# A change to a kernel

A Trainium2 kernel in Tile for eight cores. Each change is traced through the code before it is run; then its result is given, and at the end why.

## The inputs

From the reference program:

~~~python
D_MODEL = 1024
BATCH = 1
SEQ = 512
DEPTH = 1
CHUNK = 64
Q_BLOCK = 128
HEAD_DIM = 64
ROT_DIM = HEAD_DIM // 4
ROPE_THETA = 500000.0
RMS_EPS = 1e-6
A_HEADS = 4
A_QK_DIM = HEAD_DIM
A_V_DIM = 2 * HEAD_DIM
A_WIDTH = A_HEADS * A_V_DIM
B_HEADS = 8
B_QK_DIM = HEAD_DIM
B_LATENT = 128
B_OUT_DIM = HEAD_DIM
B_WIDTH = B_HEADS * B_OUT_DIM
IDX_HEADS = 8
IDX_DIM = 64
IDX_TOPK_MAX = 256
MIX_WIDTH = A_WIDTH + B_WIDTH
IN_SIZES = (A_HEADS * A_QK_DIM, A_HEADS * A_QK_DIM, A_HEADS * A_QK_DIM, A_HEADS * A_QK_DIM,
            A_HEADS * A_V_DIM,
            B_HEADS * B_QK_DIM, B_QK_DIM, B_LATENT, IDX_HEADS * IDX_DIM, IDX_DIM, IDX_HEADS)
N_IN = sum(IN_SIZES)
N_EXPERTS = 32
TOP_K = 4
D_FF = D_MODEL
SWIGLU_LIMIT = 7.0
SWIGLU_ALPHA = 1.702
EXPERT_BLOCK = 256
kernel_name = "hybrid_diffattn_dsa_moe_block"
_drawn_inputs = setup_float32
def setup_float32(seed: int = 0) -> dict:
    key = jax.random.key(0)
    ks = jax.random.split(key, 24)
    def nrm(k, shape, scale):
        return jax.random.normal(k, shape, jnp.float32) * scale
    D = D_MODEL
    return {
        "x": nrm(ks[0], (BATCH, SEQ, D), 1.0),
        "c": nrm(ks[1], (BATCH, D), 1.0),
        "norm1_g": 1.0 + nrm(ks[2], (DEPTH, D), 0.02),
        "norm2_g": 1.0 + nrm(ks[3], (DEPTH, D), 0.02),
        "w_ada": nrm(ks[4], (DEPTH, D, 6 * D), D ** -0.5),
        "b_ada": nrm(ks[5], (DEPTH, 6 * D), 0.02),
        "w_in": nrm(ks[6], (DEPTH, D, N_IN), D ** -0.5),
        "w_out": nrm(ks[7], (DEPTH, MIX_WIDTH, D), MIX_WIDTH ** -0.5),
        "a_q_norm_g": 1.0 + nrm(ks[8], (DEPTH, A_QK_DIM), 0.02),
        "a_k_norm_g": 1.0 + nrm(ks[9], (DEPTH, A_QK_DIM), 0.02),
        "a_lambda": nrm(ks[10], (DEPTH, 4, A_QK_DIM), 0.1),
        "a_sub_g": 1.0 + nrm(ks[11], (DEPTH, A_V_DIM), 0.02),
        "b_q_norm_g": 1.0 + nrm(ks[12], (DEPTH, B_QK_DIM), 0.02),
        "b_k_norm_g": 1.0 + nrm(ks[13], (DEPTH, B_QK_DIM), 0.02),
        "b_kv_norm_g": 1.0 + nrm(ks[14], (DEPTH, B_LATENT), 0.02),
        "b_w_uv": nrm(ks[15], (DEPTH, B_HEADS, B_LATENT, B_OUT_DIM), B_LATENT ** -0.5),
        "router_w": nrm(ks[16], (DEPTH, D, N_EXPERTS), D ** -0.5),
        "router_b": nrm(ks[17], (DEPTH, N_EXPERTS), 0.01),
        "w_gate": nrm(ks[18], (DEPTH, N_EXPERTS, D, D_FF), D ** -0.5),
        "b_gate": nrm(ks[19], (DEPTH, N_EXPERTS, D_FF), 0.01),
        "w_up": nrm(ks[20], (DEPTH, N_EXPERTS, D, D_FF), D ** -0.5),
        "b_up": nrm(ks[21], (DEPTH, N_EXPERTS, D_FF), 0.01),
        "w_down": nrm(ks[22], (DEPTH, N_EXPERTS, D_FF, D), D_FF ** -0.5),
        "b_down": nrm(ks[23], (DEPTH, N_EXPERTS, D), 0.01),
    }
def setup_float32(seed=0):
    import zlib
    import numpy as np
    out = dict(_drawn_inputs(seed))
    spreads = {}
    factors = {'a_q_norm_g': 5.706,
     'a_k_norm_g': 6.586,
     'b_q_norm_g': 8.0,
     'b_k_norm_g': 8.0,
     'b_kv_norm_g': 4.006,
     'router_b': 3.878,
     'b_gate': 28.45,
     'b_up': 35.23,
     'b_down': 31.874,
     'norm2_g': 2.901,
     'a_sub_g': 6.411}
    for name, (base, spread) in spreads.items():
        noise = np.random.default_rng([zlib.crc32(name.encode()), seed]).standard_normal(out[name].shape)
        drawn = base * np.exp(spread * noise) if base else spread * noise
        out[name] = __import__('jax').numpy.asarray(drawn.astype(out[name].dtype))
    for name, factor in factors.items():
        out[name] = (out[name] * factor).astype(out[name].dtype)
    return out
def setup_inputs():
    return {k: jnp.asarray(v).astype(jnp.bfloat16) for k, v in setup_float32(0).items()}
~~~

## The kernel

This version passes the check below. Parts that the changes do not touch are left out, as marked.

~~~python
import math
import numpy as np
import ml_dtypes
import concourse.bass as bass
import concourse.tile as tile
from concourse import mybir
BF = mybir.dt.bfloat16
F16 = mybir.dt.float16
F32 = mybir.dt.float32
I32 = mybir.dt.int32
AF = mybir.ActivationFunctionType
OP = mybir.AluOpType
AX = mybir.AxisListType
GROUPS = [list(range(8))]
EPS = 1e-6
NEG = -1.0e9
def input_shard_spec():
    s8 = ("core_a", "core_b", "hbm")
    return {
        "x": (None, s8, None),
        "w_ada": (None, None, s8),
        "b_ada": (None, s8),
# ... lines 23 to 29 left out
def _consts():
# ... lines 31 to 35 left out
    ctab = np.ones((8, 128, 64), np.float32)
    stab = np.zeros((8, 128, 64), np.float32)
    for p in range(128):
        if d[p] < 16:
            i = d[p] % 8
            sg = -1.0 if d[p] < 8 else 1.0
            ctab[:, p, :] = cos[:, i].reshape(8, 64)
            stab[:, p, :] = sg * sin[:, i].reshape(8, 64)
    mcol = np.zeros((8, 128, 4), np.float32)
    sel = np.zeros((8, 128, 4), np.float32)
    mrow = np.zeros((8, 512), np.float32)
    for c in range(8):
        for kb in range(4):
            for p in range(128):
                mcol[c, p, kb] = 0.0 if 2 * kb + p // 64 <= c else NEG
        mrow[c] = np.where(np.arange(512) // 64 <= c, 0.0, NEG)
        for j in range(4):
            sel[c, 4 * c + j, j] = 1.0
    ident = np.eye(128, dtype=np.float32)
    pc = np.concatenate([ctab, stab, mcol, sel, np.broadcast_to(ident, (8, 128, 128))], axis=2).reshape(8 * 128, 264)
    rot = np.zeros((128, 128), np.float32)
    blk = np.zeros((128, 128), np.float32)
    for h in range(2):
        blk[64 * h:64 * h + 64, 64 * h:64 * h + 64] = 1.0
        for i in range(8):
            rot[64 * h + i, 64 * h + 8 + i] = 1.0
            rot[64 * h + 8 + i, 64 * h + i] = 1.0
    upper = np.triu(np.ones((128, 128), np.float32), 1)
    rep = np.concatenate([np.eye(64), np.eye(64)], 1)
    rep = np.concatenate([rep, rep], 0).astype(np.float32)
    c16 = np.concatenate([ident, rot], 1).astype(np.float16)
    cbf = np.concatenate([ident, blk, upper, rep], 1).astype(ml_dtypes.bfloat16)
    return pc.astype(np.float32), mrow.astype(ml_dtypes.bfloat16), c16, cbf
def kernel(tc, ins, outs):
    nc = tc.nc
# ... lines 71 to 75 left out
    c16d = nc.inline_tensor(c16n, "cst_sixteen")
    rotd = nc.inline_tensor(c16n[:, 128:256].astype(np.float32), "cst_rotf")
    cbfd = nc.inline_tensor(cbfn, "cst_brain")
    V, S, T, P, Y = nc.vector, nc.scalar, nc.tensor, nc.gpsimd, nc.sync
    mm = T.matmul
    def bc(ap, n):
        return ap.unsqueeze(2).to_broadcast([ap.shape[0], ap.shape[1], n])
    def bm(ap, n):
        return ap.unsqueeze(1).to_broadcast([ap.shape[0], n, ap.shape[1]])
    def allgather(dst, src, pattern):
        with tc.collective(replica_groups=GROUPS, shared_outs=[dst], sems=1) as cc:
            (r,) = cc.sems
            cc.remote_dma_broadcast_einops(dst, src, remote_sem=r, repeat=pattern)
            trig = cc.last_trigger
            cc.wait_inc(r, 16, acquire=[dst])
        return trig
    def alltoall(dst, src, pattern):
        with tc.collective(replica_groups=GROUPS, shared_outs=[dst], sems=1) as cc:
            (r,) = cc.sems
            cc.remote_dma_broadcast_einops(dst, src, remote_sem=r, rearrange=pattern)
            cc.wait_inc(r, 16, acquire=[dst])
    ENG = mybir.EngineType
    SYNC = mybir.DependencyInfo(mybir.DependencyClass.Sync, mybir.DependencyReason.DATA)
    def after(load, other):
        tc.add_manual_dep(load.ins, other.ins.name, SYNC, reason="the send goes first")
    RING = 12
    with tc.sbuf_pool(name="cst", bufs=1) as cp, tc.sbuf_pool(name="ring", bufs=RING) as rp, \
            tc.psum_pool(name="ps", bufs=8) as pp, tc.sbuf_pool(name="late", bufs=1) as pl:
        def bank(dt=F32, n=512):
            return pp.tile([128, n], dt, name="bank", tag="bank")
        def view(ps, n):
            return ps[:, 0:64 * n].rearrange("p (c t) -> p c t", t=64)
        def unit():
            return rp.tile([128, 8, 512], BF, name="u", tag="u")
        pid = Y.partition_id()
        pc = cp.tile([128, 264], F32, name="pc")
        mrow = cp.tile([1, 512], BF, name="mrow")
        c16 = cp.tile([128, 256], F16, name="c16")
        cbf = cp.tile([128, 512], BF, name="cbf")
        id16, rot16 = c16[:, 0:128], c16[:, 128:256]
        idb, blkb, upb, repb = cbf[:, 0:128], cbf[:, 128:256], cbf[:, 256:384], cbf[:, 384:512]
        ctab, stab, mcol, sel, idf = pc[:, 0:64], pc[:, 64:128], pc[:, 128:132], pc[:, 132:136], pc[:, 136:264]
        onesb = cp.tile([128, 128], BF, name="onesb")
        epst = cp.tile([128, 1], F32, name="epst")
        modall = cp.tile([128, 8, 6], F32, name="modall")
        ebias = cp.tile([128, 96], F32, name="ebias")
        x1T = cp.tile([128, 8, 64], F32, name="x1T")
        md = modall[:].rearrange("p r f -> p (r f)")
        hall = cp.tile([128, 8, 8, 64], BF, name="hall")
        gall = cp.tile([32, 8, 64], F32, name="gall")
        h2 = pl.tile([128, 8, 64], F32, name="h2")
        h2h = pl.tile([128, 8, 64], F16, name="h2h")
        h2l = pl.tile([128, 8, 64], F16, name="h2l")
        h2b = pl.tile([128, 8, 64], BF, name="h2b")
        lgs = pl.tile([64, 4, 32], F32, name="lgs")
        v8r = pl.tile([64, 8], F32, name="v8r")
        nm = pl.tile([64, 4], F32, name="nm")
        gown = pl.tile([32, 64], F32, name="gown")
        rows2 = pl.tile([96, 128], BF, name="rows2")
        rotf = cp.tile([128, 128], F32, name="rotf")
        rw = pl.tile([128, 8, 32], BF, name="rw")
        rb = pl.tile([1, 32], BF, name="rb")
        dum = pl.tile([128, 1], F32, name="dum")
        dall = pl.tile([128, 8, 1], F32, name="dall")
        def rsq(dst, src, inv_n, tmp):
            S.activation(tmp, src, AF.Ln, bias=epst[:src.shape[0], :], scale=inv_n)
            S.activation(dst, tmp, AF.Exp, scale=-0.5)
# ... lines 143 to 147 left out
        def gu(e):
            for hf in range(2):
                order.append(("g", e, hf))
                order.append(("u", e, hf))
        def dn(e):
            for hf in range(2):
                order.append(("d", e, hf))
# ... lines 155 to 158 left out
        dn(3)
        def load_unit(dep=None):
            kind, e, hf = key = order.pop(0)
            u = unit()
            src = {"g": wgv, "u": wuvv, "d": wdv}[kind]
            i = Y.dma_start(out=u[:], in_=src[e, :, :, 512 * hf:512 * hf + 512])
            if dep is not None:
                after(i, dep)
            units[key] = u
        wrk = {ENG.PE, ENG.Activation, ENG.DVE, ENG.SP}
        with tc.manual_schedule(engines=wrk), tc.sbuf_pool(name="pa", bufs=1) as pa, tc.sbuf_pool(name="pw", bufs=1) as pw:
            xt = pa.tile([64, 1024], BF, name="xt")
            rowc = pa.tile([8, 128], BF, name="rowc")
            rows1 = pa.tile([22, 128], BF, name="rows1")
            rows3 = pa.tile([6, 128], BF, name="rows3")
            wuv = pa.tile([128, 8, 64], BF, name="wuv")
            lamv = pa.tile([128, 256], BF, name="lamv")
            def rowsof(ap, n):
                return ap.rearrange("o (r q) -> (o r) q", q=n)
            S.preload_act_table_set("natural_log_exp_and_others")
# ... lines 179 to 185 left out
            def adav(k):
                u = ada[0 if k < 4 else 1][:].rearrange("p a b -> p (a b)")
                return u[:, (k % 4) * 768:(k % 4) * 768 + 768]
            def ldada(g_):
                Y.dma_start(out=ada[g_][:].rearrange("p a b -> p (a b)")[:, 0:3072].rearrange("p (k n) -> p k n", n=768),
                            in_=wav[:, 4 * g_:4 * g_ + 4, :])
# ... lines 192 to 203 left out
            P.dma_start(out=rows3[5:6, :], in_=ins["b_kv_norm_g"])
            wv_ = ins["w_in"][0].rearrange("(k p) n -> p k n", p=128)
            def ld(dst, lo, hi, dep=None):
                i = Y.dma_start(out=dst, in_=wv_[:, :, lo:hi])
                if dep is not None:
                    after(i, dep)
            um, uiq, uak, uav, uaq, ubq = (unit() for _ in range(6))
            ld(um[:, :, 64:136], 2752, 2824)
            ld(um[:, :, 200:392], 2048, 2240)
            Y.dma_start(out=mrow[:], in_=mrd[bass.ds(pid, 1), :])
            tp = bank(BF)
            T.transpose(tp[:, 0:8], rowc[:], idb[0:8, 0:8])
            csl = pa.tile([128, 8], F32, name="csl")
            sl = pa.tile([128, 8], F32, name="sl")
            sl2 = pa.tile([128, 8], F32, name="sl2")
            shl = pa.tile([128, 8, 2], F16, name="shl")
            V.tensor_copy(csl[:], tp[:, 0:8])
            S.activation(sl[:], tp[:, 0:8], AF.Exp, scale=-1.0)
            V.tensor_scalar(sl[:], sl[:], 1.0, None, OP.add)
            V.reciprocal(sl[:], sl[:])
            V.tensor_tensor(sl2[:], sl[:], csl[:], OP.mult)
# ... lines 225 to 229 left out
            scr = pa.tile([64, 1024], BF, name="scr")
            ssx = pa.tile([64, 1], F32, name="ssx")
            rx = pa.tile([64, 4], F32, name="rx")
# ... lines 233 to 239 left out
            xr = pa.tile([64, 1024], F32, name="xr")
# ... lines 241 to 246 left out
            cols = cp.tile([128, 28], F32, name="cols")
            n1g, n2g, bada = cols[:, 0:8], cols[:, 8:16], cols[:, 16:22]
            tp = bank(BF)
            T.transpose(tp[:, 0:22], rows1[:], idb[0:22, 0:22])
            V.tensor_copy(cols[:, 0:22], tp[:, 0:22])
            mown = pa.tile([128, 6], F32, name="mown")
            V.tensor_reduce(mown[:], mpv, AX.X, OP.add)
            V.tensor_tensor(mown[:], mown[:], bada, OP.add)
            allgather(dall[:], dum[:], "R p f -> S p R f")
            tr_mod = allgather(modall[:], mown[:], "R p f -> S p R f")
            xrp = [bank(), bank()]
            for k in range(8):
                T.transpose(xrp[k // 4][:, 64 * (k % 4):64 * (k % 4) + 64], xr[:, 128 * k:128 * k + 128], idf[0:64, 0:64])
            S.copy(x1T[:].rearrange("p k t -> p (k t)"), xtp[:, 0:512])
            ld(uiq[:], 2240, 2752, tr_mod)
            ld(uak[:], 512, 1024, tr_mod)
            Y.dma_start(out=c16[:], in_=c16d[:, :])
            ld(uav[:], 1024, 1536, tr_mod)
            tp = bank(BF)
            T.transpose(tp[:, 0:6], rows3[:], idb[0:6, 0:6])
            V.tensor_copy(cols[:, 22:28], tp[:, 0:6])
            P.tensor_copy(um[:, :, 136:200], um[:, :, 200:264])
            after(P.dma_start(out=lamv[:], in_=ins["a_lambda"].rearrange("o a b -> o (a b)").to_broadcast([128, 256])), tr_mod)
            after(P.dma_start(out=rw[:], in_=ins["router_w"][0].rearrange("(k p) n -> p k n", p=128)), tr_mod)
            P.dma_start(out=rb[:], in_=ins["router_b"])
            gq = pa.tile([128, 4], F32, name="gq")
            V.tensor_scalar(gq[:], cols[:, 22:26], 0.125, None, OP.mult)
            gsub = pa.tile([128, 1], F32, name="gsub")
            V.tensor_scalar(gsub[:], cols[:, 26:27], 0.8, None, OP.mult)
            gkv = cols[:, 27:28]
            idf2 = pa.tile([128, 64], F32, name="idf2")
            V.tensor_copy(idf2[:], repb[:, 0:64])
            ikp = pa.tile([128, 2, 64], F16, name="ikp")
            qih = pa.tile([128, 4, 128], F16, name="qih")
            qil = pa.tile([128, 4, 128], F16, name="qil")
            qbd = pa.tile([128, 8, 128], F16, name="qbd")
            qbl = pa.tile([128, 8, 128], F16, name="qbl")
            P.memset(qbl[:], 0.0)
            P.memset(qih[:], 0.0)
            P.memset(qil[:], 0.0)
            P.memset(qbd[:], 0.0)
            ikall = pa.tile([128, 2, 8, 64], F16, name="ikall")
            kvall = pa.tile([128, 15, 8, 64], F16, name="kvall")
            kvp = pa.tile([128, 15, 64], F16, name="kvp")
            g1c = pa.tile([128, 8], F32, name="g1c")
            V.scalar_tensor_tensor(g1c[:], md[:, 8:16], 1.0, n1g, OP.add, OP.mult)
            hT = [pa.tile([128, 4, 64], F32, name="hT%d" % i) for i in range(2)]
            hhi = [pa.tile([128, 4, 64], F16, name="hhi%d" % i) for i in range(2)]
            hlo = [pa.tile([128, 4, 64], F16, name="hlo%d" % i) for i in range(2)]
            for k in range(4):
                S.activation(hT[1][:, k, :], xrp[1][:, 64 * k:64 * k + 64], AF.Identity, bias=md[:, 4 + k:5 + k], scale=g1c[:, 4 + k:5 + k])
            V.tensor_tensor(hT[0][:], view(xrp[0], 4), bc(g1c[:, 0:4], 64), OP.mult)
            V.tensor_tensor(hT[0][:], hT[0][:], bc(md[:, 0:4], 64), OP.add)
            V.tensor_copy(hhi[0][:], hT[0][:])
            V.tensor_tensor(hlo[0][:], hT[0][:], hhi[0][:], OP.subtract)
            S.copy(hhi[1][:], hT[1][:])
            V.tensor_tensor(hlo[1][:], hT[1][:], hhi[1][:], OP.subtract)
            V.tensor_copy(um[:, :, 0:64], um[:, :, 64:128])
            blkf = pa.tile([128, 128], F32, name="blkf")
            V.tensor_copy(blkf[:], blkb)
            def proj(dst, w, col, m, hs):
                n = len(hs) * 8
                i = 0
                for h in hs:
                    for k in range(8):
                        mm(dst, lhsT=w[:, k, col:col + m], rhs=h[k // 4][:, k % 4, :], start=(i == 0), stop=(i == n - 1))
                        i += 1
            def ropemm(raw, nch):
                rp_ = bank()
                mm(rp_[:, 0:nch * 64], lhsT=rotf[:], rhs=raw, start=True, stop=True)
                return view(rp_, nch)
            def sbuf(ps, nch, eng=None):
                raw = pw.tile([128, nch, 64], F32, name="raw%d" % nch)
                S.copy(raw[:], view(ps, nch))
                return raw[:]
            def sumsq(ps, nch, ones, dt=F32):
                sq = pw.tile([128, 8, 64], dt, name="sq%d" % (dt == F32))
                S.activation(sq[:, 0:nch], ps, AF.Square)
                ss = bank()
                mm(ss[:, 0:nch * 64], lhsT=ones, rhs=sq[:, 0:nch], start=True, stop=True)
                return view(ss, nch)
            def rstd(ssv, nch, inv_n):
                ln = pw.tile([128, 8, 64], F32, name="ln")
                rs = pw.tile([128, 8, 64], F32, name="rs")
                rsq(rs[:, 0:nch], ssv, inv_n, ln[:, 0:nch])
                return rs
            both = (hhi, hlo)
            pik, piq = bank(), bank()
            proj(pik[:, 0:64], um, 0, 128, both)
            raw = sbuf(pik, 1)
            for c in range(2):
                proj(view(piq, 4)[:, c, :], uiq, 128 * c, 128, both)
            rpi = ropemm(raw, 1)
            i1 = pa.tile([128, 64], F32, name="i1")
            i2 = pa.tile([128, 64], F32, name="i2")
            V.tensor_tensor(i1[:], raw[:, 0, :], ctab, OP.mult)
            V.tensor_tensor(i2[:], rpi[:, 0, :], stab, OP.mult)
            V.tensor_tensor(i1[:], i1[:], i2[:], OP.add)
            V.tensor_copy(ikp[:, 0, :], i1[:])
            V.tensor_tensor(ikp[:, 1, :], i1[:], ikp[:, 0, :], OP.subtract)
            tr_ik = allgather(ikall[:], ikp[:], "R p a t -> S p a R t")
            ld(uaq[:], 0, 512, tr_ik)
            ld(ubq[:], 1536, 2048, tr_ik)
            uo = [unit(), unit()]
            wov = ins["w_out"][0].rearrange("(k p) n -> p k n", p=128)
            for i in range(2):
                Y.dma_start(out=uo[i][:], in_=wov[:, :, 512 * i:512 * i + 512])
            for c in range(2, 4):
                proj(view(piq, 4)[:, c, :], uiq, 128 * c, 128, both)
            raw4 = sbuf(piq, 4)
            iwp = bank()
            for hf in range(2):
                i = 0
                for k in range(8):
                    for h in both:
                        mm(iwp[64 * hf:64 * hf + 64, 0:8], lhsT=h[k // 4][:, k % 4, :], rhs=um[:, k, 128:136], start=(i == 0), stop=(i == 15))
                        i += 1
            rpq = ropemm(raw4, 4)
            psk, psv = bank(), bank()
            pskv, psvv = view(psk, 5), view(psv, 5)
# ... lines 367 to 369 left out
            t1 = pw.tile([128, 8, 64], F32, name="t1")
            t2 = pw.tile([128, 8, 64], F32, name="t2")
# ... lines 372 to 374 left out
            for hf in range(2):
                pr, cr = slice(64 * hf, 64 * hf + 64), slice(64 * hf, 64 * hf + 64)
                S.copy(qih[pr, :, cr], t1[pr, 0:4, :])
                V.tensor_tensor(qil[pr, :, cr], t1[pr, 0:4, :], qih[pr, :, cr], OP.subtract)
            wsel = pa.tile([128, 4], F32, name="wsel")
            iwsc = (8 ** -0.5) * (64 ** -0.5)
# ... lines 381 to 383 left out
            wdg = pa.tile([128, 4, 64], F32, name="wdg")
            V.tensor_tensor(wdg[:], bm(idf2[:], 4), bc(wsel[:], 64), OP.mult)
            sps = bank()
            rels = {}
            def sc_qk(j):
                ps = bank()
                for i, (a, b) in enumerate(((qih, 0), (qih, 1), (qil, 0))):
                    mm(ps[:], lhsT=a[:, j, :], rhs=ikall[:, b], start=(i == 0), stop=(i == 2))
                rels[j] = pw.tile([128, 512], F32, name="rel%d" % (j % 2))
                S.activation(rels[j][:], ps[:], AF.Relu)
            def sc_w(j):
                mm(sps[0:64, :], lhsT=wdg[:, j, :], rhs=rels[j][:], start=False, stop=(j == 3))
            mm(sps[0:64, :], lhsT=onesb[0:1, 0:64], rhs=mrow[:], start=True, stop=False)
            ssk = sumsq(pskv, 5, blkf[:])
            sc_qk(0)
            rs = rstd(ssk, 5, 1.0 / 64)
            kn = pw.tile([128, 8, 64], F32, name="kn")
            V.scalar_tensor_tensor(kn[:, 0:4], pskv[:, 0:4], cols[:, 23:24], rs[:, 0:4], OP.mult, OP.mult)
            V.scalar_tensor_tensor(kn[:, 4:5], pskv[:, 4:5], cols[:, 25:26], rs[:, 4:5], OP.mult, OP.mult)
            sc_qk(1)
            sc_w(0)
            sc_qk(2)
            sc_w(1)
            sc_qk(3)
            sc_w(2)
            sc_w(3)
            sc0 = pa.tile([64, 512], F32, name="sc0")
            S.copy(sc0[:], sps[0:64, :])
            rpk = ropemm(kn[:, 0:5], 5)
            proj(psvv[:, 4, :], um, 264, 128, (hhi,))
            for c in range(4):
                proj(psvv[:, c, :], uav, 128 * c, 128, (hhi,))
            t1 = pw.tile([128, 8, 64], F32, name="t1")
            t2 = pw.tile([128, 8, 64], F32, name="t2")
            V.tensor_tensor(t1[:, 0:5], kn[:, 0:5], bm(ctab, 5), OP.mult)
            V.tensor_tensor(t2[:, 0:5], rpk, bm(stab, 5), OP.mult)
            V.tensor_tensor(t1[:, 0:5], t1[:, 0:5], t2[:, 0:5], OP.add)
            S.copy(kvp[:, 0:5, :], t1[:, 0:5])
            V.tensor_tensor(kvp[:, 10:15, :], t1[:, 0:5], kvp[:, 0:5, :], OP.subtract)
            ssl = sumsq(psvv[:, 4:5, :], 1, onesb[:], BF)
            rs = rstd(ssl, 1, 1.0 / 128)
            V.tensor_tensor(kvp[:, 9:10, :], psvv[:, 4:5, :], rs[:, 0:1], OP.mult)
            S.copy(kvp[:, 5:9, :], psvv[:, 0:4, :])
            tr_kv = allgather(kvall[:], kvp[:], "R p a t -> S p a R t")
            after(P.dma_start(out=wuv[:], in_=ins["b_w_uv"][0].rearrange("h c d -> c h d")), tr_kv)
            for i, n_ in enumerate(("b_gate", "b_up", "b_down")):
                P.dma_start(out=rows2[32 * i:32 * i + 32, :], in_=ins[n_][0].rearrange("e (f q) -> (e f) q", q=128))
            for _ in range(RING - 2):
                load_unit(tr_kv)
            wka = pa.tile([64, 512], F32, name="wka")
            wkb = pa.tile([64, 512], F32, name="wkb")
            selb = pa.tile([64, 512], BF, name="selb")
            def topk():
                cur = sps[0:64, :]
                for r in range(16):
                    v8 = pw.tile([64, 8], F32, name="v8")
                    V.max(v8[:], cur)
                    yield
                    nxt = wka if r % 2 == 0 else wkb
                    V.match_replace(nxt[:], v8[:], cur, -3.0e38)
                    cur = nxt[:]
                    yield
                V.tensor_tensor(wka[:], cur, sc0[:], OP.is_equal)
                V.tensor_scalar(selb[:], wka[:], NEG, None, OP.mult)
            tk = topk()
            def step(n):
                for _ in range(n):
                    next(tk, None)
            def qproj(u):
                ps = bank()
                psq = view(ps, 4)
                for c in range(4):
                    proj(psq[:, c, :], u, 128 * c, 128, both)
                ssq = sumsq(psq, 4, blkf[:])
                return psq, rstd(ssq, 4, 1.0 / 64)
            def qfin(half, gi, psq, rs):
                kn = pw.tile([128, 8, 64], F32, name="kn")
                V.scalar_tensor_tensor(kn[:, 0:4], psq, gq[:, gi:gi + 1], rs[:, 0:4], OP.mult, OP.mult)
                rpv = ropemm(kn[:, 0:4], 4)
                t1 = pw.tile([128, 8, 64], F32, name="t1")
                t2 = pw.tile([128, 8, 64], F32, name="t2")
# ... lines 465 to 472 left out
            lp = pa.tile([128, 2, 64], F32, name="lp")
            l2 = pa.tile([128, 2], F32, name="l2")
            neglam = pa.tile([128, 1], F32, name="neglam")
# ... lines 476 to 482 left out
            step(2)
            V.tensor_tensor(neglam[:], l2[:, 1:2], l2[:, 0:1], OP.subtract)
            V.tensor_scalar(neglam[:], neglam[:], -0.2, None, OP.add)
            vtok = pa.tile([128, 4, 640], F16, name="vtok")
            mx = pa.tile([128, 8], F32, name="mx")
            sm = pa.tile([128, 8], F32, name="sm")
            rc = pa.tile([128, 8], F32, name="rc")
            dg = pa.tile([128, 8, 128], F16, name="dg")
            pj = {}
            def vtokens(kb):
                tp = bank(F16, 1024)
                for c in range(5):
                    T.transpose(tp[:, 128 * c:128 * c + 128], kvall[:, 5 + c, 2 * kb:2 * kb + 2, :], id16)
                S.copy(vtok[:, kb, :], tp[:, 0:640])
            def scores(j):
                ps = bank()
                kc = min(j, 4)
                mm(ps[:], lhsT=onesb[0:1, :], rhs=mrow[:], start=True, stop=False)
                mm(ps[:], lhsT=qbl[:, j, :], rhs=kvall[:, kc], start=False, stop=False)
                mm(ps[:], lhsT=qbd[:, j, :], rhs=kvall[:, 10 + kc], start=False, stop=False)
                mm(ps[:], lhsT=qbd[:, j, :], rhs=kvall[:, kc], start=False, stop=(j < 4))
                return ps
            def expo(j, ps):
                V.tensor_reduce(mx[:, j:j + 1], ps[:], AX.X, OP.max, negate=True)
                p = pw.tile([128, 512], F16, name="p%d" % (j % 4))
                S.activation(p[:], ps[:], AF.Exp, bias=mx[:, j:j + 1], accum_out=sm[:, j:j + 1])
                pj[j] = p
            def diag(j):
                V.reciprocal(rc[:, j:j + 1], sm[:, j:j + 1])
                if 2 <= j < 4:
                    V.tensor_scalar(dg[:, j, :], id16, rc[:, j:j + 1], neglam[:, 0:1], OP.mult, OP.mult)
                else:
                    V.tensor_scalar(dg[:, j, :], id16, rc[:, j:j + 1], None, OP.mult)
            def transmm(js):
                ps = bank()
                for kb in range(4):
                    for i, j in enumerate(js):
                        mm(ps[:, 128 * kb:128 * kb + 128], lhsT=pj[j][:, 128 * kb:128 * kb + 128], rhs=dg[:, j, :],
                           start=(i == 0), stop=(i == len(js) - 1))
                return ps
            def transev(ps, nm_, eng):
                pt = pw.tile([128, 4, 128], F16, name=nm_)
                dst = pt[:].rearrange("p a b -> p (a b)")
                if eng is S:
                    S.copy(dst, ps[:])
                else:
                    V.tensor_copy(dst, ps[:])
                return pt
            abT = pa.tile([128, 8, 64], F16, name="abT")
# ... lines 532 to 559 left out
            step(4)
            V.scalar_tensor_tensor(abT[:, 0:4, :], opv, gsub[:, 0:1], rs[:, 0:4], OP.mult, OP.mult)
            psb = {j: scores(j) for j in range(4, 8)}
            g2c = pa.tile([128, 8], F32, name="g2c")
            V.scalar_tensor_tensor(g2c[:], md[:, 32:40], 1.0, n2g, OP.add, OP.mult)
            mps = [bank(), bank()]
            def outp(half, ks, st, sp):
                for dch in range(4):
                    for k in ks:
                        mm(view(mps[half], 4)[:, dch, :], lhsT=uo[half][:, k, 128 * dch:128 * dch + 128], rhs=abT[:, k, :],
                           start=(st and k == ks[0]), stop=(sp and k == ks[-1]))
            step(99)
            for j in range(4, 8):
                mm(psb[j][:], lhsT=repb[0:64, :], rhs=selb[:], start=False, stop=True)
            for j in range(4, 8):
                expo(j, psb[j])
                if j > 4:
                    diag(j - 1)
            diag(7)
            opb = bank()
            def pv(j, pt):
                for kb in range(4):
                    mm(opb[:, 128 * (j - 4):128 * (j - 4) + 128], lhsT=vtok[:, kb, 512:640], rhs=pt[:, kb, :], start=(kb == 0), stop=(kb == 3))
            prev = None
            for j in range(4, 8):
# ... lines 585 to 589 left out
            ol = pa.tile([128, 8, 64], F16, name="ol")
# ... lines 591 to 600 left out
            sq = pw.tile([128, 8, 64], BF, name="sqx")
# ... lines 602 to 609 left out
            xg = pw.tile([128, 8, 64], F32, name="t1")
            V.tensor_tensor(xg[:], x1T[:], bc(g2c[:], 64), OP.mult)
            r2 = pa.tile([128, 2, 64], F32, name="r2")
# ... lines 613 to 637 left out
        with tc.manual_schedule(engines=moe), tc.sbuf_pool(name="pm", bufs=1) as pm:
            while order:
                load_unit()
            iot = pm.tile([128, 256], BF, name="iot")
            P.iota(iot[:], pattern=[[1, 256]], base=1, channel_multiplier=0, allow_small_or_imprecise_dtypes=True)
            xe = [pm.tile([128, 8, 256], BF, name="xe%d" % i) for i in range(2)]
            gt = [pm.tile([128, 8, 256], BF, name="gt%d" % i) for i in range(2)]
            ut = pm.tile([128, 8, 256], BF, name="ut")
            th = pm.tile([128, 8, 256], BF, name="th")
            ty = [pm.tile([128, 8, 256], BF, name="ty%d" % i) for i in range(2)]
            y = [pm.tile([128, 2, 1024], BF, name="y%d" % i) for i in range(2)]
            pt = [pm.tile([128, 2, 512], BF, name="ptm%d" % i) for i in range(4)]
            pe = [pm.tile([128, 4, 256], BF, name="pe%d" % i) for i in range(4)]
            pg = pm.tile([128, 4, 256], BF, name="peg")
            p01 = pm.tile([128, 8, 512], BF, name="p01")
# ... lines 653 to 662 left out
            h2t = pm.tile([128, 4, 1024], BF, name="h2t")
# ... lines 664 to 674 left out
            go = pm.tile([128, 4, 4], F32, name="go")
            mk = pm.tile([128, 4, 4], BF, name="mk")
# ... lines 677 to 685 left out
            cnf = pm.tile([1, 8], F32, name="cnf")
            cni = pm.tile([1, 12], I32, name="cni")
# ... lines 688 to 692 left out
            pos = pm.tile([128, 4, 4], F32, name="pos")
            V.scalar_tensor_tensor(pos[:], pps[:, 0:16].rearrange("p (b e) -> p b e", e=4), 1.0, mk[:], OP.add, OP.mult)
            nreg = {}
            def regs(eng, nm_, slot, c_, hi):
                r = eng.value_load(cni[0:1, c_:c_ + 1], min_val=1, max_val=hi)
                sr = eng.shape_register(slot)
                eng.move_shape([sr], [[(1, r)]])
                nreg[nm_, c_] = sr
            def onehot(e):
                for b in range(4):
                    V.tensor_scalar(pe[e][:, b, :], iot[:], pos[:, b, e:e + 1], None, OP.is_equal)
# ... lines 704 to 706 left out
            regs(V, "v", 0, 0, 256)
            def dyn(ap, nm_, i):
                return ap.shape_from_register(nreg[nm_, i])
            def gather(e):
                x_ = xe[e % 2]
                for dch in range(8):
                    ps = bank()
                    for b in range(4):
                        mm(dyn(ps[:, 0:256], "t", e), lhsT=h2t[:, b, 128 * dch:128 * dch + 128],
                           rhs=dyn(pe[e][:, b, :], "t", e), start=(b == 0), stop=(b == 3))
                    if dch % 2 == 0:
                        S.activation(dyn(x_[:, dch, :], "s", e), dyn(ps[:, 0:256], "s", e), AF.Copy)
                    else:
                        V.tensor_copy(dyn(x_[:, dch, :], "v", e), dyn(ps[:, 0:256], "v", e))
            def scatter_onehot(e):
                for b in range(4):
                    V.tensor_scalar(pg[:, b, :], iot[:], pos[:, b, e:e + 1], go[:, b, e:e + 1], OP.is_equal, OP.mult)
            def scatter_t(e):
                for c in range(2):
                    tpp = bank(BF, 1024)
                    for b in range(4):
                        T.transpose(tpp[:, 128 * b:128 * b + 128], pg[:, b, 128 * c:128 * c + 128], idb)
                    if c == 0:
                        S.copy(pt[e][:, 0, :], tpp[:, 0:512])
                    else:
                        S.activation(dyn(pt[e][:, 1, :], "s", 4 + e), dyn(tpp[:, 0:512], "s", 4 + e), AF.Copy)
# ... lines 733 to 766 left out
            def totok(e):
                t_ = ty[e % 2]
                tpy = bank(BF, 1024)
                for dch in range(8):
                    T.transpose(tpy[:, 128 * dch:128 * dch + 128], t_[:, dch, 0:128], idb)
                S.copy(y[e % 2][:, 0, 0:512], tpy[:, 0:512])
                V.tensor_copy(y[e % 2][:, 0, 512:1024], tpy[:, 512:1024])
                for q in range(2):
                    ps = bank()
                    for i in range(4):
                        mm(dyn(ps[:, 128 * i:128 * i + 128], "t", 8 + e), lhsT=t_[:, 4 * q + i, 128:256], rhs=dyn(idb, "t", 8 + e), start=True, stop=True)
                    S.activation(dyn(y[e % 2][:, 1, 512 * q:512 * q + 512], "s", 4 + e), dyn(ps[:], "s", 4 + e), AF.Copy)
            def combine(es, dch, extra=None):
                ps = bank()
                n = len(es)
                for i, e in enumerate(es):
                    mm(ps[:], lhsT=y[e % 2][:, 0, 128 * dch:128 * dch + 128], rhs=pt[e][:, 0, :], start=(i == 0), stop=False)
                if extra is not None:
                    mm(ps[:], lhsT=idb, rhs=extra, start=False, stop=False)
                for i, e in enumerate(es):
                    mm(dyn(ps[:], "t", 4 + e), lhsT=y[e % 2][:, 1, 128 * dch:128 * dch + 128], rhs=dyn(pt[e][:, 1, :], "t", 4 + e), start=False, stop=(i == n - 1))
                return ps
            def chunk_regs(e):
                regs(T, "t", 4 + e, 4 + e, 512)
                regs(T, "t", 8 + e, 8 + e, 128)
                regs(S, "s", 4 + e, 4 + e, 512)
# ... lines 793 to 822 left out
            oo = pm.tile([64, 1024], BF, name="oo")
            fo_ = pm.tile([128, 8, 64], F32, name="fo_")
# ... lines 825 to 856 left out
~~~

## The check

Each version is built for the chip and then run in the instruction-level simulator with its race detector on. The run must end, and the outputs must be finite and agree with the reference within bounds. A version can fail by a data race, a semaphore race, a deadlock, NaN or inf, wrong values, a read of memory that it has not written, or a refusal by the build. The simulator fills memory that was never written with NaN and refuses most reads of bytes that still belong to an earlier tile. Tile gives a tile its slot at its first write; tiles of one tag take their slots in the order in which the code first writes them, while other ready work may be reordered; a deadlock over slots is found when the kernel is built.

## Change 1, to the kernel above

~~~diff
--- before.py
+++ after.py
@@ -52,7 +52,14 @@
         for j in range(4):
             sel[c, 4 * c + j, j] = 1.0
     ident = np.eye(128, dtype=np.float32)
-    pc = np.concatenate([ctab, stab, mcol, sel, np.broadcast_to(ident, (8, 128, 128))], axis=2).reshape(8 * 128, 264)
+    anti = np.zeros((8, 128, 49), np.float32)
+    for k in range(49):
+        anti[:, k, 48 - k] = 1.0
+    want = np.zeros((8, 128, 1), np.float32)
+    for c in range(8):
+        want[c] = 64.0 * min(128, 64 * (c + 1))
+    pc = np.concatenate([ctab, stab, mcol, sel, np.broadcast_to(ident, (8, 128, 128)),
+                         anti, want], axis=2).reshape(8 * 128, 314)
     rot = np.zeros((128, 128), np.float32)
     blk = np.zeros((128, 128), np.float32)
     for h in range(2):
@@ -108,13 +115,14 @@
         def unit():
             return rp.tile([128, 8, 512], BF, name="u", tag="u")
         pid = Y.partition_id()
-        pc = cp.tile([128, 264], F32, name="pc")
+        pc = cp.tile([128, 314], F32, name="pc")
         mrow = cp.tile([1, 512], BF, name="mrow")
         c16 = cp.tile([128, 256], F16, name="c16")
         cbf = cp.tile([128, 512], BF, name="cbf")
         id16, rot16 = c16[:, 0:128], c16[:, 128:256]
         idb, blkb, upb, repb = cbf[:, 0:128], cbf[:, 128:256], cbf[:, 256:384], cbf[:, 384:512]
         ctab, stab, mcol, sel, idf = pc[:, 0:64], pc[:, 64:128], pc[:, 128:132], pc[:, 132:136], pc[:, 136:264]
+        anti, want = pc[0:49, 264:313], pc[0:1, 313:314]
         onesb = cp.tile([128, 128], BF, name="onesb")
         epst = cp.tile([128, 1], F32, name="epst")
         modall = cp.tile([128, 8, 6], F32, name="modall")
@@ -209,8 +217,14 @@
                     after(i, dep)
             um, uiq, uak, uav, uaq, ubq = (unit() for _ in range(6))
             ld(um[:, :, 64:136], 2752, 2824)
-            ld(um[:, :, 200:392], 2048, 2240)
+            Y.dma_start(out=uiq[:, 0:4, :], in_=wv_[:, 0:4, 2240:2752])
             Y.dma_start(out=mrow[:], in_=mrd[bass.ds(pid, 1), :])
+            def warm(n, dep=None):
+                ps = bank()
+                for i in range(n):
+                    w_ = mm(ps[:], lhsT=idb, rhs=cbf[:], start=True, stop=True)
+                    if dep is not None and i == 0:
+                        after(w_, dep)
             tp = bank(BF)
             T.transpose(tp[:, 0:8], rowc[:], idb[0:8, 0:8])
             csl = pa.tile([128, 8], F32, name="csl")
@@ -258,10 +272,11 @@
             for k in range(8):
                 T.transpose(xrp[k // 4][:, 64 * (k % 4):64 * (k % 4) + 64], xr[:, 128 * k:128 * k + 128], idf[0:64, 0:64])
             S.copy(x1T[:].rearrange("p k t -> p (k t)"), xtp[:, 0:512])
-            ld(uiq[:], 2240, 2752, tr_mod)
+            after(Y.dma_start(out=uiq[:, 4:8, :], in_=wv_[:, 4:8, 2240:2752]), tr_mod)
             ld(uak[:], 512, 1024, tr_mod)
+            ld(um[:, :, 200:392], 2048, 2240, tr_mod)
             Y.dma_start(out=c16[:], in_=c16d[:, :])
-            ld(uav[:], 1024, 1536, tr_mod)
+            warm(10)
             tp = bank(BF)
             T.transpose(tp[:, 0:6], rows3[:], idb[0:6, 0:6])
             V.tensor_copy(cols[:, 22:28], tp[:, 0:6])
@@ -281,13 +296,20 @@
             qil = pa.tile([128, 4, 128], F16, name="qil")
             qbd = pa.tile([128, 8, 128], F16, name="qbd")
             qbl = pa.tile([128, 8, 128], F16, name="qbl")
-            P.memset(qbl[:], 0.0)
             P.memset(qih[:], 0.0)
             P.memset(qil[:], 0.0)
+            P.memset(qbl[:], 0.0)
             P.memset(qbd[:], 0.0)
+            blkf = pa.tile([128, 128], F32, name="blkf")
+            V.tensor_copy(blkf[:], blkb)
+            onesf = pa.tile([128, 1], F32, name="onesf")
+            V.memset(onesf[:], 1.0)
+            V.tensor_copy(um[:, :, 0:64], um[:, :, 64:128])
             ikall = pa.tile([128, 2, 8, 64], F16, name="ikall")
-            kvall = pa.tile([128, 15, 8, 64], F16, name="kvall")
-            kvp = pa.tile([128, 15, 64], F16, name="kvp")
+            kall = pa.tile([128, 10, 8, 64], F16, name="kall")
+            vall = pa.tile([128, 5, 8, 64], F16, name="vall")
+            kp = pa.tile([128, 10, 64], F16, name="kp")
+            vp = pa.tile([128, 5, 64], F16, name="vp")
             g1c = pa.tile([128, 8], F32, name="g1c")
             V.scalar_tensor_tensor(g1c[:], md[:, 8:16], 1.0, n1g, OP.add, OP.mult)
             hT = [pa.tile([128, 4, 64], F32, name="hT%d" % i) for i in range(2)]
@@ -301,9 +323,6 @@
             V.tensor_tensor(hlo[0][:], hT[0][:], hhi[0][:], OP.subtract)
             S.copy(hhi[1][:], hT[1][:])
             V.tensor_tensor(hlo[1][:], hT[1][:], hhi[1][:], OP.subtract)
-            V.tensor_copy(um[:, :, 0:64], um[:, :, 64:128])
-            blkf = pa.tile([128, 128], F32, name="blkf")
-            V.tensor_copy(blkf[:], blkb)
             def proj(dst, w, col, m, hs):
                 n = len(hs) * 8
                 i = 0
@@ -334,8 +353,7 @@
             pik, piq = bank(), bank()
             proj(pik[:, 0:64], um, 0, 128, both)
             raw = sbuf(pik, 1)
-            for c in range(2):
-                proj(view(piq, 4)[:, c, :], uiq, 128 * c, 128, both)
+            proj(view(piq, 4)[:, 0, :], uiq, 0, 128, both)
             rpi = ropemm(raw, 1)
             i1 = pa.tile([128, 64], F32, name="i1")
             i2 = pa.tile([128, 64], F32, name="i2")
@@ -345,13 +363,14 @@
             V.tensor_copy(ikp[:, 0, :], i1[:])
             V.tensor_tensor(ikp[:, 1, :], i1[:], ikp[:, 0, :], OP.subtract)
             tr_ik = allgather(ikall[:], ikp[:], "R p a t -> S p a R t")
+            ld(uav[:], 1024, 1536, tr_ik)
             ld(uaq[:], 0, 512, tr_ik)
             ld(ubq[:], 1536, 2048, tr_ik)
             uo = [unit(), unit()]
             wov = ins["w_out"][0].rearrange("(k p) n -> p k n", p=128)
             for i in range(2):
                 Y.dma_start(out=uo[i][:], in_=wov[:, :, 512 * i:512 * i + 512])
-            for c in range(2, 4):
+            for c in range(1, 4):
                 proj(view(piq, 4)[:, c, :], uiq, 128 * c, 128, both)
             raw4 = sbuf(piq, 4)
             iwp = bank()
@@ -384,7 +403,10 @@
             wdg = pa.tile([128, 4, 64], F32, name="wdg")
             V.tensor_tensor(wdg[:], bm(idf2[:], 4), bc(wsel[:], 64), OP.mult)
             sps = bank()
+            sph = sps[:, 0:256]
             rels = {}
+            def halves(ap, h):
+                return ap.rearrange("p (r h t) -> p r h t", h=2, t=32)[:, :, h, :]
             def sc_qk(j):
                 ps = bank()
                 for i, (a, b) in enumerate(((qih, 0), (qih, 1), (qil, 0))):
@@ -392,24 +414,20 @@
                 rels[j] = pw.tile([128, 512], F32, name="rel%d" % (j % 2))
                 S.activation(rels[j][:], ps[:], AF.Relu)
             def sc_w(j):
-                mm(sps[0:64, :], lhsT=wdg[:, j, :], rhs=rels[j][:], start=False, stop=(j == 3))
-            mm(sps[0:64, :], lhsT=onesb[0:1, 0:64], rhs=mrow[:], start=True, stop=False)
+                for h in range(2):
+                    mm(sph[64 * h:64 * h + 64, :], lhsT=wdg[:, j, :], rhs=halves(rels[j][:], h), start=False, stop=(j == 3))
+            mm(sph, lhsT=onesb[0:1, :], rhs=halves(mrow[:], 0), start=True, stop=False)
             ssk = sumsq(pskv, 5, blkf[:])
-            sc_qk(0)
             rs = rstd(ssk, 5, 1.0 / 64)
             kn = pw.tile([128, 8, 64], F32, name="kn")
             V.scalar_tensor_tensor(kn[:, 0:4], pskv[:, 0:4], cols[:, 23:24], rs[:, 0:4], OP.mult, OP.mult)
             V.scalar_tensor_tensor(kn[:, 4:5], pskv[:, 4:5], cols[:, 25:26], rs[:, 4:5], OP.mult, OP.mult)
+            sc_qk(0)
             sc_qk(1)
+            rpk = ropemm(kn[:, 0:5], 5)
             sc_w(0)
             sc_qk(2)
             sc_w(1)
-            sc_qk(3)
-            sc_w(2)
-            sc_w(3)
-            sc0 = pa.tile([64, 512], F32, name="sc0")
-            S.copy(sc0[:], sps[0:64, :])
-            rpk = ropemm(kn[:, 0:5], 5)
             proj(psvv[:, 4, :], um, 264, 128, (hhi,))
             for c in range(4):
                 proj(psvv[:, c, :], uav, 128 * c, 128, (hhi,))
@@ -418,37 +436,83 @@
             V.tensor_tensor(t1[:, 0:5], kn[:, 0:5], bm(ctab, 5), OP.mult)
             V.tensor_tensor(t2[:, 0:5], rpk, bm(stab, 5), OP.mult)
             V.tensor_tensor(t1[:, 0:5], t1[:, 0:5], t2[:, 0:5], OP.add)
-            S.copy(kvp[:, 0:5, :], t1[:, 0:5])
-            V.tensor_tensor(kvp[:, 10:15, :], t1[:, 0:5], kvp[:, 0:5, :], OP.subtract)
+            S.copy(kp[:, 0:5, :], t1[:, 0:5])
+            V.tensor_tensor(kp[:, 5:10, :], t1[:, 0:5], kp[:, 0:5, :], OP.subtract)
+            tr_k = allgather(kall[:], kp[:], "R p a t -> S p a R t")
+            sc_qk(3)
+            sc_w(2)
+            sc_w(3)
             ssl = sumsq(psvv[:, 4:5, :], 1, onesb[:], BF)
+            S.copy(vp[:, 0:4, :], psvv[:, 0:4, :])
             rs = rstd(ssl, 1, 1.0 / 128)
-            V.tensor_tensor(kvp[:, 9:10, :], psvv[:, 4:5, :], rs[:, 0:1], OP.mult)
-            S.copy(kvp[:, 5:9, :], psvv[:, 0:4, :])
-            tr_kv = allgather(kvall[:], kvp[:], "R p a t -> S p a R t")
+            V.tensor_tensor(vp[:, 4:5, :], psvv[:, 4:5, :], rs[:, 0:1], OP.mult)
+            tr_kv = allgather(vall[:], vp[:], "R p a t -> S p a R t")
+            sc0 = pa.tile([128, 256], F32, name="sc0")
+            S.copy(sc0[:], sph)
             after(P.dma_start(out=wuv[:], in_=ins["b_w_uv"][0].rearrange("h c d -> c h d")), tr_kv)
             for i, n_ in enumerate(("b_gate", "b_up", "b_down")):
                 P.dma_start(out=rows2[32 * i:32 * i + 32, :], in_=ins[n_][0].rearrange("e (f q) -> (e f) q", q=128))
             for _ in range(RING - 2):
                 load_unit(tr_kv)
-            wka = pa.tile([64, 512], F32, name="wka")
-            wkb = pa.tile([64, 512], F32, name="wkb")
-            selb = pa.tile([64, 512], BF, name="selb")
+            ROUNDS = 11
+            wka = pa.tile([128, 256], F32, name="wka")
+            wkb = pa.tile([128, 256], F32, name="wkb")
+            selb = pa.tile([128, 256], BF, name="selb")
+            lst = pa.tile([128, 8 * ROUNDS], F32, name="lst")
+            lts = pa.tile([49, 128], F32, name="lts")
+            mgd = pa.tile([128, 49], F32, name="mgd")
+            thr = pa.tile([128, 1], F32, name="thr")
+            cnt = pa.tile([128, 1], F32, name="cnt")
+            bad = pa.tile([1, 1], I32, name="bad")
+            fulla, fullb = xr[:, 0:512], xr[:, 512:1024]
             def topk():
-                cur = sps[0:64, :]
-                for r in range(16):
-                    v8 = pw.tile([64, 8], F32, name="v8")
-                    V.max(v8[:], cur)
-                    yield
+                cur = sph
+                for r in range(ROUNDS):
+                    v8 = lst[:, 8 * r:8 * r + 8]
+                    yield V.max(v8, cur)
                     nxt = wka if r % 2 == 0 else wkb
-                    V.match_replace(nxt[:], v8[:], cur, -3.0e38)
+                    if r < ROUNDS - 1:
+                        yield V.match_replace(nxt[:], v8, cur, -3.0e38)
                     cur = nxt[:]
-                    yield
-                V.tensor_tensor(wka[:], cur, sc0[:], OP.is_equal)
-                V.tensor_scalar(selb[:], wka[:], NEG, None, OP.mult)
+            def topk_end():
+                lt = bank()
+                T.transpose(lt[0:49, 0:128], lst[:, 39:88], idf)
+                V.tensor_copy(lts[:, 0:64], lt[0:49, 64:128])
+                S.copy(lts[:, 64:128], lt[0:49, 0:64])
+                rv = bank()
+                mm(rv[:, 0:49], lhsT=lts[:], rhs=anti, start=True, stop=True)
+                V.tensor_tensor(mgd[:], rv[:, 0:49], lst[:, 39:88], OP.min)
+                V.tensor_reduce(thr[:], mgd[:], AX.X, OP.max)
+                V.tensor_scalar(thr[:], thr[:], 0.5 * NEG, None, OP.max)
+                V.tensor_scalar(wka[:], sc0[:], thr[:, 0:1], 0.0, OP.is_ge, OP.add, accum_out=cnt[:])
+                tot = bank()
+                mm(tot[0:1, 0:1], lhsT=cnt[:], rhs=onesf[:], start=True, stop=True)
+                V.tensor_scalar(selb[:], sc0[:], thr[:, 0:1], NEG, OP.is_lt, OP.mult)
+                V.tensor_scalar(bad[:], tot[0:1, 0:1], want, None, OP.not_equal)
+                flag = nc.values_load(bad[0:1, 0:1], engines=[ENG.DVE, ENG.PE], min_val=0, max_val=1)
+                with tc.If(flag > 0):
+                    up = bank()
+                    mm(up[0:64, 0:256], lhsT=idf[:, 64:128], rhs=sc0[:], start=True, stop=True)
+                    V.tensor_copy(halves(fulla, 0), sc0[0:64, :].rearrange("p (r t) -> p r t", t=32))
+                    V.tensor_copy(halves(fulla, 1), up[0:64, 0:256].rearrange("p (r t) -> p r t", t=32))
+                    a_, b_ = fulla, fullb
+                    for r in range(16):
+                        V.max(lst[0:64, 0:8], a_)
+                        V.match_replace(b_, lst[0:64, 0:8], a_, -3.0e38)
+                        a_, b_ = b_, a_
+                    V.tensor_scalar(fullb, a_, -2.0e38, NEG, OP.is_gt, OP.mult)
+                    V.tensor_copy(selb[0:64, :].rearrange("p (r t) -> p r t", t=32), halves(fullb, 0))
+                    dn_ = bank()
+                    V.tensor_copy(wka[0:64, :].rearrange("p (r t) -> p r t", t=32), halves(fullb, 1))
+                    mm(dn_[64:128, 0:256], lhsT=idf[0:64, 0:64], rhs=wka[0:64, :], start=True, stop=True)
+                    V.tensor_copy(selb[64:128, :], dn_[64:128, 0:256])
             tk = topk()
+            last = [None]
             def step(n):
                 for _ in range(n):
-                    next(tk, None)
+                    i = next(tk, None)
+                    if i is not None:
+                        last[0] = i
             def qproj(u):
                 ps = bank()
                 psq = view(ps, 4)
@@ -492,15 +556,15 @@
             def vtokens(kb):
                 tp = bank(F16, 1024)
                 for c in range(5):
-                    T.transpose(tp[:, 128 * c:128 * c + 128], kvall[:, 5 + c, 2 * kb:2 * kb + 2, :], id16)
+                    T.transpose(tp[:, 128 * c:128 * c + 128], vall[:, c, 2 * kb:2 * kb + 2, :], id16)
                 S.copy(vtok[:, kb, :], tp[:, 0:640])
             def scores(j):
                 ps = bank()
                 kc = min(j, 4)
                 mm(ps[:], lhsT=onesb[0:1, :], rhs=mrow[:], start=True, stop=False)
-                mm(ps[:], lhsT=qbl[:, j, :], rhs=kvall[:, kc], start=False, stop=False)
-                mm(ps[:], lhsT=qbd[:, j, :], rhs=kvall[:, 10 + kc], start=False, stop=False)
-                mm(ps[:], lhsT=qbd[:, j, :], rhs=kvall[:, kc], start=False, stop=(j < 4))
+                mm(ps[:], lhsT=qbl[:, j, :], rhs=kall[:, kc], start=False, stop=False)
+                mm(ps[:], lhsT=qbd[:, j, :], rhs=kall[:, 5 + kc], start=False, stop=False)
+                mm(ps[:], lhsT=qbd[:, j, :], rhs=kall[:, kc], start=False, stop=(j < 4))
                 return ps
             def expo(j, ps):
                 V.tensor_reduce(mx[:, j:j + 1], ps[:], AX.X, OP.max, negate=True)
@@ -569,8 +633,11 @@
                         mm(view(mps[half], 4)[:, dch, :], lhsT=uo[half][:, k, 128 * dch:128 * dch + 128], rhs=abT[:, k, :],
                            start=(st and k == ks[0]), stop=(sp and k == ks[-1]))
             step(99)
+            warm(8, last[0])
+            topk_end()
             for j in range(4, 8):
-                mm(psb[j][:], lhsT=repb[0:64, :], rhs=selb[:], start=False, stop=True)
+                for h in range(2):
+                    mm(halves(psb[j][:], h), lhsT=repb[64 * h:64 * h + 64, :], rhs=selb[64 * h:64 * h + 64, :], start=False, stop=(h == 1))
             for j in range(4, 8):
                 expo(j, psb[j])
                 if j > 4:
~~~

### Trace

1. Hunks in order.
   - `_consts`: `pc` widens from 264 to 314 columns (`anti` 49, `want` 1).
   - `pc` tile and slices `anti`, `want`.
   - The `um[200:392]` load moves later, `uiq` loads in two halves, and `warm` is defined with one bank.
   - After `tr_mod`: second half of `uiq`, then `uak`, then `um`. The `uav` load leaves, and `warm(10)` arrives.
   - Memset order changes; `blkf` and the `um[0:64]` copy move, and `onesf` is new; `kvall`/`kvp` split into `kall`/`vall`/`kp`/`vp`.
   - `piq` projection splits 1+3 instead of 2+2; `uav` loads after `tr_ik`.
   - Indexer scores go to `sph` [128,256], two 32-token halves of each chunk on two partition halves.
   - Two gathers replace one.
   - Top-k: 11 rounds per half, a merge, a count, and an `If` fallback.
   - `vtokens`/`scores` take the new names.
   - The selection is added to each `psb[j]` by two matmuls.

2. `pc` widths: 64+64+4+4+128 = 264, plus 49 plus 1 = 314, matching the reshape and the tile. `anti` is 264:313 on 49 partitions and `want` is 313:314. The load of `pc` is in left-out lines.

3. Is `um[136:200]` copied before its source arrives? `ld(um[:, :, 200:392], ..., tr_mod)` stands before `P.tensor_copy(um[:, :, 136:200], um[:, :, 200:264])`, so Tile orders that read after the write. The load waits only for `tr_mod`, issued earlier, so no cycle arises. The `um[0:64]` copy reads 64:128, loaded by the first `ld`.

4. Could ring slots deadlock? First writes remain um, uiq, uak, uav, uaq, ubq, uo0, uo1. The moved `uav` load still precedes `uaq`. It waits for `tr_ik`, whose payload needs `um`, the h tiles, `rotf` and `pc`. Its reader comes later. The order of slots is unchanged.

5. `piq`: c=0 is finished before c=1..3 start. Each later start clears bits over the bank but not data, and c=0 is never accumulated again. The values stay.

6. `sph`: the start matmul uses `onesb[0:1, :]` and `halves(mrow[:], 0)`, giving 8x32 = 256 columns on 128 partitions. Both halves share one mask, because it is constant in a 64-token chunk. The eight `sc_w` matmuls (j=0..3, h=0,1) use lhsT [128,64] and write partitions 0:64 or 64:128 with start=False. All contract over 128 rows. Bits were set in all four quadrants, so they add.

7. Gathers: `kp` 0:5 by S, 5:10 by V; `vp` 0:4 by S, 4:5 by V; each before its gather. `scores` reads `kall[kc]` and `kall[5+kc]`, with kc up to 4, so the highest index is 9. `vtokens` reads `vall` 0..4. Every slice has a writer.

8. Does the merge select 128? `lst` holds 88 values per half. Columns 39:88 make 49. `lts` swaps partition halves, and `rv[p,n]` = `lts[48-n,p]`. `mgd[n]` = min(A[39+n], B[87-n]). The counts are (40+n)+(88-n) = 128: n=0 gives 40+88, n=24 gives 64+64, n=48 gives 88+40. The maximum of these is the 128th largest when neither half holds more than 88 of them. For c=0 only 32 are valid in each half, so the floor 0.5*NEG decides and the count is 64x64, as `want` says. For c=1, index 63 in both halves is the last valid value. A wrong total sets `bad`, and the fallback runs.

9. Generator: 11 max and 10 replaces give 21 yields; by `step(99)` it is exhausted, and `last[0]` keeps the last real instruction. `lst` is complete before `topk_end`. The fallback's `fulla` gets both interleaved halves before its max, and 16 swaps return `a_` to `fulla`. `selb` is written in full before the `If`.

10. Banks at `topk_end`: four `psb`, `sps`, warm, `lt`, `rv` are eight. `sps` frees after the last max and `S.copy(sc0[:], sph)`, both ahead of `lt`, so `tot` can find a slot. `mps` takes a slot only at first write, later. Operands: `mgd` takes one PSUM input and one SBUF input, which is legal.

11. Now the selection: `mm(halves(psb[j][:], h), lhsT=repb[64 * h:64 * h + 64, :], rhs=selb[64 * h:64 * h + 64, :], ...)`. For j=4, h=0 contracts over partitions 0:64 and h=1 over 64:128. `repb` rows 64:128 repeat rows 0:64, so the values fit. Start and stop flags: bits are set by `scores`, and the Trainium skill's PSUM page gives `last_mm` no effect, so h=0 without stop does not change data.

12. Do those two writes conflict? Operand start partitions 0 and 64 place them in different row groups, each with 64 rows. Both outputs span 128 partitions of the one bank `psb[4]`, interleaved by 32 columns, thus the same bank and the same quadrants. Disjoint columns do not help: the PSUM page of the skill says different row tiles may not access one bank at the same time, and reports the error at 4 or more fp32 columns; here each writes 256.

13. Is there a line that separates them? The TensorE page has matmuls start and complete in program order, yet it also shows tiles in different row groups running concurrently, about 4 ns apart. Between h=0 and h=1 there is only loop order on PE: no `after`, no other-engine dependency. Tile gives two TensorE instructions queue order only, which its notes call insufficient across row tiles. Before the change, one matmul over `repb[0:64, :]` did this work, so the pair is new. It repeats for j=4..7. Between j and j+1 the banks differ, which is harmless.

14. The remaining K=64 matmul, into `dn_[64:128, 0:256]`, is alone in its bank. The two warm-ups use K=128 and one bank with no reader.

15. Weighing: steps 2 to 10 close. The one open place is the pair of row-tile writes into each `psb[j]`, adjacent on every schedule. It ranks first, as a PSUM bank conflict; whether the check watches matmul against matmul is the uncertainty, and if it does not, the version would pass. The forecast is a bank conflict, held with moderate confidence.

Verdict before the run: it fails with a data race (chance of passing: 45 in 100).

### Result

The version failed with a data race.

~~~text
concourse.bass_interp.WorkerRaceCondition: Worker process crashed during simulation: 1 (exit code 1), 2 (exit code 1), 3 (exit code 1), 4 (exit code 1), 5 (exit code 1), 6 (exit code 1), 7 (exit code 1), 8 (exit code 1)
Worker 1 raised bass_rust.PsumBankConflict: PSUM bank conflict (core 0): PE WRITE(bank_1061) and the earlier PE WRITE(bank_1061) both use PSUM bank 7, partitions 0-31, and nothing orders them: the earlier instruction is PE instruction #1101 and engine PE is only synchronized with PE instructions through #1099. PSUM collision: two Tensor Engine matmuls from different row tiles (stationary operands at SBUF partitions 0 and 64, tiling mode 64x128) write the same PSUM bank quadrant (partitions 0-127 and 0-127) without ordering. The PE array runs different row tiles of one tiling mode concurrently; [cut]
Prior Instruction I-1162 :  PE Matmult wait:S[DVE_88]>=135 out=[dt.float32@bank_1061_set:[[512, 128], [64, 8], [1, 32]]] in=[dt.bfloat16@selb_731_set:[[256, 64], [1, 256]], dt.bfloat16@cbf_111_set+384:[[512, 64], [1, 128]]] start_tensor_calc=False stop_tensor_calc=False tile_size=(64, 128) tile_position=(0, 0) ldweights=False  update:S[PE_88]++1 layer=timed_kernel
Current Instruction I-1163 :  PE Matmult wait:S[DVE_88]>=137 out=[dt.float32@bank_1061_set+32:[[512, 128], [64, 8], [1, 32]]] in=[dt.bfloat16@selb_731_set+16384:[[256, 64], [1, 256]], dt.bfloat16@cbf_111_set+33152:[[512, 64], [1, 128]]] start_tensor_calc=False stop_tensor_calc=True tile_size=(64, 128) tile_position=(64, 0) ldweights=False  update:S[PE_88]++1 layer=timed_kernel
Prior Instruction Traceback:
File "kernel.py", line 640, in kernel
mm(halves(psb[j][:], h), lhsT=repb[64 * h:64 * h + 64, :], rhs=selb[64 * h:64 * h + 64, :], start=False, stop=(h == 1))
~~~

## Trying a fix

Steps 12 and 13 found it: I-1162 and I-1163, the h=0 and h=1 matmuls, run at row positions 0 and 64 in mode 64x128, both writing bank_1061. PE is synchronized only through #1099, not #1101. Both must use all 128 rows, with zero weights for the other half.

~~~diff
--- before.py
+++ after.py
@@ -305,4 +305,8 @@
             onesf = pa.tile([128, 1], F32, name="onesf")
             V.memset(onesf[:], 1.0)
+            rep2 = pa.tile([128, 2, 128], BF, name="rep2")
+            V.memset(rep2[:], 0.0)
+            for h in range(2):
+                V.tensor_copy(rep2[64 * h:64 * h + 64, h, :], repb[64 * h:64 * h + 64, :])
             V.tensor_copy(um[:, :, 0:64], um[:, :, 64:128])
             ikall = pa.tile([128, 2, 8, 64], F16, name="ikall")
@@ -638,5 +642,5 @@
             for j in range(4, 8):
                 for h in range(2):
-                    mm(halves(psb[j][:], h), lhsT=repb[64 * h:64 * h + 64, :], rhs=selb[64 * h:64 * h + 64, :], start=False, stop=(h == 1))
+                    mm(halves(psb[j][:], h), lhsT=rep2[:, h, :], rhs=selb[:], start=False, stop=(h == 1))
             for j in range(4, 8):
                 expo(j, psb[j])
~~~

Both matmuls now occupy the whole array height, so no two row tiles meet in a bank and PE queue order suffices. Zero rows of `rep2` add zero because all of `selb` is finite. `rep2` takes 512 bytes per partition, less than the 3584 saved by narrowing `sc0`, `wka`, `wkb` and `selb`, even with the change's other new tiles. What remains is a later fault or a wrong selection that the first stop hid. Chance of passing: 84 in 100.

The patched version passed the check.

The run confirms that with `rep2` and K=128 nothing else stops the version, and that its outputs agree with the reference; it was not run on a chip. The patch cures the fault: the two writes no longer come from different row tiles. "Both must use all 128 rows" is too strong: a wait of the second write on the first one's completion would also order the pair. No other printed place needs mending.

## Why change 1 failed

The rule that decides is in the message and on the Trainium skill's PSUM page: different row tiles may not write one bank and quadrant at the same time, and disjoint columns do not excuse it. Before the change, one matmul per `psb[j]` from `repb[0:64, :]` did this work, after `scores` matmuls that contract over all 128 partitions or over one row at partition 0. The fault is real on a chip too: for such writes the page reports error 1004 at 4 or more fp32 columns.

The trace in hindsight. The forecast was right, and steps 11 to 13 decided it. One clause is false, without consequence: step 10's "`sps` frees after the last max". After round 0 `cur` is `wka` or `wkb`, so the vector engine's last read of `sps` is the `match_replace` of round 0, and `sps` frees after that and `S.copy(sc0[:], sph)`. Its conclusion, that `tot` can find a slot, stands. The doubt in step 15, whether the check watches matmul against matmul, is settled: it does. The merge of step 8 comes before the conflict, because `selb` depends on it, but the failing run ended before its outputs were compared. The patched version passed with the merge and the fallback unchanged, though whether the `If` body ran is not shown for either version.

To carry over. When one matmul is split into several that accumulate into the same PSUM bank, compare the start partitions and row counts of their stationary operands: different row tiles of one tiling mode writing one bank and quadrant need an ordering beyond the PE queue, even at disjoint columns.
